# A change to a kernel

A Trainium2 kernel in raw Bass for eight cores. Each change is traced through the code before it is run; then its result is given, and at the end why.

## The inputs

From the reference program:

~~~python
D_MODEL = 1024
BATCH = 16
SEQ = 2048
DEPTH = 1
SB_HEADS = 8
SB_HEAD_DIM = 64
MLA_HEADS = 8
MLA_NOPE_DIM = 64
MLA_ROPE_DIM = 32
MLA_V_DIM = 64
Q_LORA_RANK = 384
KV_LORA_RANK = 256
D_FF = 2816
CONV_WIDTH = 3
BLOCK_Q = 128
ROPE_BASE = 10000.0
EPS = 1e-6
SB_WIDTH = SB_HEADS * SB_HEAD_DIM
MLA_WIDTH = MLA_HEADS * MLA_V_DIM
MIX_WIDTH = SB_WIDTH + MLA_WIDTH
IN_COLS = 3 * SB_WIDTH + Q_LORA_RANK + KV_LORA_RANK + MLA_ROPE_DIM
MLA_QK_DIM = MLA_NOPE_DIM + MLA_ROPE_DIM
def setup_inputs(seed: int = 0) -> dict:
    key = jax.random.key(seed)
    ks = jax.random.split(key, 20)
    f32 = jnp.float32
    def nrm(k, shape, fan_in):
        return jax.random.normal(k, shape, f32) * (fan_in ** -0.5)
    def gain(k, shape):
        return 1.0 + 0.02 * jax.random.normal(k, shape, f32)
    x = jax.random.normal(ks[0], (BATCH, SEQ, D_MODEL), f32)
    offset = jax.random.randint(ks[1], (BATCH, 1), 0, 1024, dtype=jnp.int32)
    positions = (jnp.arange(SEQ, dtype=jnp.int32)[None, :] + offset).astype(jnp.int32)
    return {
        "x": x,
        "positions": positions,
        "g_mix": gain(ks[2], (DEPTH, D_MODEL)),
        "w_in": nrm(ks[3], (DEPTH, D_MODEL, IN_COLS), D_MODEL),
        "g_cq": gain(ks[4], (DEPTH, Q_LORA_RANK)),
        "w_uq": nrm(ks[5], (DEPTH, Q_LORA_RANK, MLA_HEADS * MLA_QK_DIM), Q_LORA_RANK),
        "g_ckv": gain(ks[6], (DEPTH, KV_LORA_RANK)),
        "w_ukv": nrm(ks[7], (DEPTH, KV_LORA_RANK, MLA_HEADS * (MLA_NOPE_DIM + MLA_V_DIM)), KV_LORA_RANK),
        "g_sb_out": gain(ks[8], (DEPTH, SB_WIDTH)),
        "g_mla_out": gain(ks[9], (DEPTH, MLA_WIDTH)),
        "w_out": nrm(ks[10], (DEPTH, MIX_WIDTH, D_MODEL), MIX_WIDTH),
        "g_ffn": gain(ks[11], (DEPTH, D_MODEL)),
        "w_up": nrm(ks[12], (DEPTH, D_MODEL, 2 * D_FF), D_MODEL),
        "conv_w": nrm(ks[13], (DEPTH, CONV_WIDTH, 2 * D_FF), CONV_WIDTH),
        "conv_b": 0.01 * jax.random.normal(ks[14], (DEPTH, 2 * D_FF), f32),
        "w_down": nrm(ks[15], (DEPTH, D_FF, D_MODEL), D_FF),
        "g_final": gain(ks[16], (D_MODEL,)),
    }
~~~

## The kernel

This version passes the check below. Parts that the changes do not touch are left out, as marked.

~~~python
import contextlib
import math
import numpy as np
import ml_dtypes
import concourse.bass as bass
import concourse.mybir as mybir
from concourse.bass_utils import run_bass_kernel_spmd
F32 = mybir.dt.float32
BF16 = mybir.dt.bfloat16
I32 = mybir.dt.int32
U8 = mybir.dt.uint8
AF = mybir.ActivationFunctionType
ALU = mybir.AluOpType
D = 1024
NCORES = 8
EPS = 1e-6
DFF = 2816
NJ = DFF // 128
SB_SCALE = 64 ** -0.5
MLA_SCALE = 96 ** -0.5
TWO_PI = 2.0 * math.pi
CW1 = 6.28125
CW2 = TWO_PI - CW1
PI_SAFE = 3.1415925
WSLOTS = 6
WCOLS = 8 * 256
class Arena:
    def __init__(self, ap, limit):
        self.ap, self.off, self.limit = ap, 0, limit
    def take(self, shape, dt):
        esz = {F32: 4, BF16: 2, I32: 4}[dt]
        free = 1
        for s in shape[1:]:
            free *= s
        nbytes = (free * esz + 31) // 32 * 32
        assert self.off + nbytes <= self.limit, ("arena overflow", self.off, nbytes, self.limit)
        v = self.ap[:, self.off:self.off + free * esz].bitcast(dt)
        self.off += nbytes
        if len(shape) == 3:
            v = v.rearrange("p (a b) -> p a b", a=shape[1])
        elif len(shape) == 4:
            v = v.rearrange("p (a b c) -> p a b c", a=shape[1], b=shape[2])
        return v
class Banks:
    def __init__(self):
        self.taken = [0] * 8
        self.filled = [0] * 8
        self.at = {}
    def use(self, key, bank, takers=1):
        self.filled[bank] += 1
        before = self.taken[bank]
        self.taken[bank] += takers
        self.at[key] = (bank, before, self.filled[bank], self.taken[bank])
class Tally:
    def __init__(self):
        self.n, self.at = 0, {}
    def add(self, key):
        self.n += 1
        self.at[key] = self.n
def build_program(S, NSEQ):
    NB = S // 128
    NT = S // 512
    NU = NSEQ * NT
    assert S % 512 == 0
    nc = bass.Bass("TRN2", target_bir_lowering=False, dynamic_dma_scratch_size=2048)
    def din(name, shape, dt):
        return nc.dram_tensor(name, list(shape), dt, kind="ExternalInput").ap()
    def scratch(name, shape):
        return nc.dram_tensor(name, list(shape), BF16).ap()
# ... lines 70 to 87 left out
    out_d = nc.dram_tensor("out", [NSEQ, S, D], F32, kind="ExternalOutput").ap()
# ... lines 89 to 91 left out
    WC = {"ca": 8 * 208, "cb": 2048, "in": 2048, "uq": 3 * 384, "ukv": 2 * 1024, "out": 2048, "up": 2048}
    def wcols(group, row):
        if group == "dn":
            return 6 * 256 if row % 3 == 2 else WCOLS
        return WC[group]
# ... lines 97 to 100 left out
    def sb_pieces(T):
        return [(pair, hh, kb, max(0, (kb - 4 * T) * 128))
                for pair in range(4) for kb in range(4 * T + 3, -1, -1) for hh in range(2)]
    def ml_pieces(T):
        return [(h, kb, max(0, (kb - 4 * T) * 128)) for h in range(8) for kb in range(4 * T + 3, -1, -1)]
    SBP = [sb_pieces(T) for T in range(NT)]
    MLP = [ml_pieces(T) for T in range(NT)]
    def lags(t, n, k):
        return [t - lag if 0 <= t - lag < n else None for lag in range(k)]
    COST = {"tr": 480, "c": 2240, "ctr": 300, "qk": 1720, "v": 1760, "mA": 920, "mC": 480, "otr": 480,
            "op": 1760, "htr": 480, "ug": 1720, "uv": 1720, "dn": 2400, "norm": 500, "on": 500, "hn": 500, "en": 500, "mB": 500}
    def y_mp(u):
        st = [] if 0 <= u < NU else [("none", -1, 0)] * 25
        for t in range(8 + 2 if 0 <= u < NU else 0):
            if 0 <= t - 1 < 8:
                st.append(("mB", u, t - 1))
            if 0 <= t - 2 < 8:
                st.append(("mC", u, t - 2))
            if t < 8:
                st.append(("mA", u, t))
        return st + [("mstore", u, 0)]
    def y_up(u):
        st = []
        for j in range(NJ + 1):
            if j < NJ:
                st.append(("ug", u, j))
            if j:
                st.append(("cv", u, j - 1))
            if j < NJ:
                st += [("uv", u, j), ("cg", u, j)]
            if j:
                st.append(("gt", u, j - 1))
        return st
    def y_dense(u):
        n, p, d = u + 1, u - 1, u - 2
        m = u if u else -1
        st = [("xload", n, 0), ("xload", n, 1), ("mA", m, 0), ("qn", n, 0), ("dn", d, 0), ("mB", m, 0), ("mA", m, 1), ("norm", n, 0),
              ("xload", n, 2), ("qn", n, 1), ("dn", d, 1), ("mB", m, 1), ("mC", m, 0), ("mA", m, 2), ("tr", n, 0), ("norm", n, 1),
              ("xload", n, 3), ("qn", n, 2), ("mB", m, 2), ("mC", m, 1), ("mA", m, 3), ("dn", d, 2), ("norm", n, 2), ("mB", m, 3),
              ("mC", m, 2), ("mA", m, 4), ("tr", n, 1), ("qn", n, 3), ("mB", m, 4), ("mC", m, 3), ("mA", m, 5), ("dn", d, 3),
              ("norm", n, 3), ("mB", m, 5), ("mC", m, 4), ("mA", m, 6), ("tr", n, 2), ("mB", m, 6), ("mC", m, 5), ("mA", m, 7),
              ("tr", n, 3), ("mB", m, 7), ("mC", m, 6), ("mC", m, 7), ("mstore", m, 0)]
        st += [("dn", d, 4), ("dn", d, 5), ("dn", d, 6), ("dn", d, 7), ("dn", d, 8), ("c", n, 0), ("dn", d, 9), ("c", n, 1), ("ctr", n, 0),
               ("dn", d, 10), ("c", n, 2), ("ctr", n, 1), ("dn", d, 11), ("c", n, 3), ("ctr", n, 2), ("krope", n, 0), ("qo", p, 0),
               ("on", p, 0), ("ctr", n, 3), ("dn", d, 12), ("dn", d, 13), ("qe", d, 0), ("dn", d, 14), ("en", d, 0), ("qe", d, 1),
               ("otr", p, 0), ("dn", d, 15), ("en", d, 1), ("qe", d, 2), ("qo", p, 1), ("en", d, 2), ("qe", d, 3), ("qk", n, 4),
               ("en", d, 3), ("on", p, 1), ("qo", p, 2)]
        st += [("xl", p, i) for i in range(4)]
        st += [("qk", n, 5), ("otr", p, 1), ("on", p, 2), ("qo", p, 3), ("qk", n, 6), ("otr", p, 2), ("on", p, 3), ("qk", n, 7),
               ("kstore", n, 0), ("op", p, 0), ("otr", p, 3), ("op", p, 1), ("qk", n, 0), ("op", p, 2), ("op", p, 3), ("qk", n, 1),
               ("op", p, 4), ("op", p, 5), ("qk", n, 2), ("qh", p, 0), ("op", p, 6), ("hn", p, 0), ("qh", p, 1), ("qk", n, 3),
               ("op", p, 7), ("htr", p, 0), ("hn", p, 1), ("qh", p, 2), ("v", n, 0), ("htr", p, 1), ("hn", p, 2), ("qh", p, 3), ("v", n, 1),
               ("htr", p, 2), ("hn", p, 3), ("v", n, 2), ("htr", p, 3), ("v", n, 3), ("vstore", n, 0)]
        return [it for it in st if 0 <= it[1] < NU]
    def y_tail():
        p, d = NU - 1, NU - 2
        st = [("dn", d, 0), ("qo", p, 0), ("dn", d, 1), ("qo", p, 1), ("on", p, 0), ("dn", d, 2), ("on", p, 1), ("otr", p, 0), ("dn", d, 3), ("qo", p, 2),
              ("otr", p, 1), ("dn", d, 4), ("on", p, 2), ("qo", p, 3), ("dn", d, 5), ("on", p, 3), ("otr", p, 2), ("dn", d, 6), ("otr", p, 3)]
        st += [("dn", d, i) for i in range(7, 14)]
        st += [("qe", d, 0), ("dn", d, 14), ("en", d, 0), ("xl", p, 0), ("qe", d, 1), ("dn", d, 15), ("en", d, 1), ("xl", p, 1), ("qe", d, 2),
               ("en", d, 2), ("xl", p, 2), ("qe", d, 3), ("en", d, 3), ("xl", p, 3)]
        st += [("op", p, i) for i in range(5)]
        st += [("qh", p, 0), ("op", p, 5), ("hn", p, 0), ("qh", p, 1), ("op", p, 6), ("htr", p, 0), ("hn", p, 1), ("qh", p, 2), ("op", p, 7),
               ("htr", p, 1), ("hn", p, 2), ("qh", p, 3), ("htr", p, 2), ("hn", p, 3), ("htr", p, 3)]
        last = [("dn", p, i) for i in range(13)]
        for i in range(4):
            last += [("qe", p, i), ("en", p, i)] + ([("dn", p, 13 + i)] if i < 3 else [])
        return st + y_up(p) + last
    def y_first():
        mp = y_mp(0)
        st = [("tab", 0, 0)] + [("xload", 0, i) for i in range(4)]
        st += [("qn", 0, 0), ("qn", 0, 1), ("norm", 0, 0), ("tr", 0, 0), ("norm", 0, 1), ("qn", 0, 2), ("tr", 0, 1),
               ("norm", 0, 2), ("qn", 0, 3), ("tr", 0, 2), ("norm", 0, 3), ("c", 0, 0), ("tr", 0, 3), ("c", 0, 1),
               ("ctr", 0, 0), ("c", 0, 2), ("ctr", 0, 1), ("c", 0, 3), ("ctr", 0, 2), ("qk", 0, 4), ("ctr", 0, 3),
               ("qk", 0, 5), ("krope", 0, 0), ("qk", 0, 6), ("qk", 0, 7), ("kstore", 0, 0)]
        st += [("v", 0, i) for i in range(4)] + [("vstore", 0, 0)] + mp[:3]
        for oc in range(4):
            st += [("qk", 0, oc)] + mp[3 + 5 * oc:8 + 5 * oc]
        return st + mp[23:]
    def woven(xs, ys):
        def placed(items, cost):
            total = sum(cost) or 1
            at, out = 0, []
            for it, c in zip(items, cost):
                out.append(((at + c / 2) / total, it))
                at += c
            return out
        px = placed(xs, [it[3] for it in xs])
        py = placed(ys, [COST.get(it[0], 1) for it in ys])
        return [it for _, it in sorted(px + py, key=lambda p: p[0])]
    def x_sb(u):
        p = SBP[u % NT]
        out = []
        for t in range(len(p) + 4):
            f = 512 - p[min(t, len(p) - 1)][3]
            out += [("sa", u, t, f), ("sb", u, t, 3 * f)]
        return out
    def x_ml(u):
        p = MLP[u % NT]
        out = []
        for t in range(len(p) + 2):
            f = 512 - p[min(t, len(p) - 1)][2]
            out += [("ma", u, t, f), ("mb", u, t, f)]
        return out
    ORDER = y_first()
    BEFORE = len(ORDER)
# ... lines 207 to 209 left out
    AFTER = len(ORDER)
    ORDER += y_tail()
    def on_scalar(kind, u, i):
        turn = {"mC": u, "qo": u + 1, "otr": u + 1, "qh": u + 1, "htr": u + 1}.get(kind, u - 1)
        light = turn < 0 or turn >= NU or turn % NT < 2
        return kind in ("c", "qe") or light and (kind in ("qn", "qo", "qh") or i % 2 == 0)
    RSTD = {"norm": "qn", "on": "qo", "hn": "qh", "en": "qe", "c": "c"}
# ... lines 217 to 220 left out
    TRN = {"norm": "tr", "on": "otr", "hn": "htr"}
# ... lines 222 to 227 left out
    def ybank(key, takers=1):
        nonlocal ny
        bank = 5 + ny % 3 if BEFORE <= place < AFTER else ny % 8
        if place < BEFORE:
            early[bank] = key
        bk.use(key, bank, takers)
        ny += 1
    def slab(item, group, row, end):
        slab_no.setdefault(item, []).append(len(slab_end))
        slab_end.append(end)
        slab_src.append((group, row))
    for place, it in enumerate(ORDER):
        kind, u, i = it[0], it[1], it[2]
        b, T = divmod(u, NT)
# ... lines 242 to 311 left out
                slab(it, "in", 4, (u, "v", 3))
                slab(it, "in", 5, (u, "v", 3))
            ybank((u, "v", i))
        elif kind == "mA":
            if i == 0:
                slab(it, "uq", 0, (u, "mq", 6))
                slab(it, "uq", 1, (u, "mq", 7))
                slab(it, "ukv", 0, (u, "mkv", 7))
            ybank((u, "mq", i))
            ybank((u, "mkv", i))
        elif kind == "mB":
            kcp_c.add((u, i))
        elif kind == "mC":
            ybank((u, "mtr", i))
        elif kind == "op":
            if i % 4 == 0:
                slab(it, "out", i // 2, (u, "op", i + 3))
                slab(it, "out", i // 2 + 1, (u, "op", i + 3))
            ybank((u, "op", i))
# ... lines 331 to 343 left out
    at = bk.at
    NW = len(slab_end)
# ... lines 346 to 351 left out
    with contextlib.ExitStack() as es:
        def sbt(name, shape, dt):
            return es.enter_context(nc.sbuf_tensor(name, list(shape), dt))
        def sem(name):
            return es.enter_context(nc.semaphore(name))
        ARENA_BYTES = 221 * 1024 + 512
        arena = Arena(sbt("arena", [128, ARENA_BYTES], U8), ARENA_BYTES)
# ... lines 359 to 364 left out
        cos_t = [arena.take([128, NB, 16], F32) for _ in range(NSEQ)]
        sin_t = [arena.take([128, NB, 16], F32) for _ in range(NSEQ)]
# ... lines 367 to 387 left out
        LKS = [arena.take([128, 512], BF16) for _ in range(4)]
# ... lines 389 to 393 left out
        vmst4 = vmst.rearrange("p h (a d) -> p h a d", a=4)
# ... lines 395 to 398 left out
        x1 = arena.take([128, 4, D], F32)
        hT = arena.take([128, 8, 512], BF16)
        hF = arena.take([128, 8, 512], BF16)
        xn = [arena.take([128, D], BF16) for _ in range(2)]
        cn = [arena.take([128, 640], BF16) for _ in range(2)]
        cT = arena.take([128, 5, 512], BF16)
        qtm = [arena.take([128, 4, 96], BF16) for _ in range(2)]
        ktm = [arena.take([128, 4, 96], BF16) for _ in range(2)]
        qr = arena.take([128, 4, 32], F32)
        rq = [arena.take([128, 4, 16], F32) for _ in range(4)]
        gT_flat = arena.take([128, NJ * 512], BF16)
        gT = gT_flat.rearrange("p (a b) -> p a b", a=NJ)
        cgv = [arena.take([128, 2, 514], F32) for _ in range(2)]
        cg, cv = ([t_[:, half, :] for t_ in cgv] for half in range(2))
        th = [arena.take([128, 512], F32) for _ in range(2)]
        junk = th[1].bitcast(BF16)
        hc = arena.take([128, 2 * NJ, 2], F32)
        rec = [arena.take([128, 4], F32) for _ in range(4)]
        tmp = gT_flat.bitcast(F32)
# ... lines 418 to 423 left out
        banks = [es.enter_context(nc.psum_tensor("pb%d" % i, [128, 512], F32)) for i in range(8)]
# ... lines 425 to 434 left out
        l_v = [sem("l_v%d" % i) for i in range(2)]
        l_xt = [sem("l_xt%d" % i) for i in range(2)]
        l_x1 = [sem("l_x1_%d" % i) for i in range(4)]
        st_k, st_v, st_km, st_vm = sem("st_k"), sem("st_v"), sem("st_km"), sem("st_vm")
        st_y = [sem("st_y%d" % i) for i in range(4)]
        s_act, s_dve = sem("s_act"), sem("s_dve")
        d_ms, d_msv, d_rs, d_krc, d_xn, d_kro = (sem(n) for n in ("d_ms", "d_msv", "d_rs", "d_krc", "d_xn", "d_kro"))
        d_trv, d_trig = sem("d_trv"), sem("d_trig")
        d_sp, d_lkz, d_lks, d_av = (sem(n) for n in ("d_sp", "d_lkz", "d_lks", "d_av"))
        d_qr, d_qtm, d_mcopy, d_kcp = (sem(n) for n in ("d_qr", "d_qtm", "d_mcopy", "d_kcp"))
        d_y = sem("d_y")
        d_lin, d_cg, d_cv, d_th, d_sg, d_gt, d_hc, d_hz = (
            sem(n) for n in ("d_lin", "d_cg", "d_cv", "d_th", "d_sg", "d_gt", "d_hc", "d_hz"))
        a_end = []
        n_av = 0
        for u, what, p in a_list:
            T = u % NT
            if what == "s":
                pair, hh, kb, ql = SBP[T][p]
# ... lines 454 to 460 left out
            else:
                a_end.append((full[at[end][0]], at[end][2]))
        def is_full(eng, key):
            i, _, n, _ = at[key]
            eng.wait_ge(full[i], n)
            return banks[i]
        def is_taken(eng, key):
            i, _, _, n = at[key]
            eng.wait_ge(free[i], n)
        def freed(key):
            return free[at[key][0]]
        def wait_sp(eng, u, p):
            eng.wait_ge(d_sp, sp_c.at[(u, p)])
        def wait_a(eng, u, what, p):
            is_taken(eng, (u, "c" if what == "s" else "mz", p))
        def wait_av(eng, k):
            if k >= 0:
                s, v = a_end[k]
                eng.wait_ge(s, v)
        def x_of(u, i):
            return xt[i % 2] if u else x1[:, i, :]
        def x_landed(eng, u, i):
            if u:
                eng.wait_ge(l_xt[i % 2], 16 * (2 * (u - 1) + i // 2 + 1))
            else:
                eng.wait_ge(l_x1[i], 16)
        def slots_free(done, nw):
            return nw < NW and (nw < WSLOTS or slab_end[nw - WSLOTS] in done)
        def slot_is_free(eng, nw):
            if nw >= WSLOTS:
                is_full(eng, slab_end[nw - WSLOTS])
                old = slab_src[nw - WSLOTS]
                if first[old] == nw - WSLOTS:
                    eng.wait_ge(st_w[nw % WSLOTS], 16 * sum(1 for n in first.values() if n % WSLOTS == nw % WSLOTS and n < nw))
        def slab_landed(eng, n):
            casts = sum(1 for m in first.values() if m % WSLOTS == n % WSLOTS and m <= n)
            if first[slab_src[n]] == n:
                eng.wait_ge(l_c[n % WSLOTS], 16 * casts)
            else:
                eng.wait_ge(l_w[n % WSLOTS], 16 * (n // WSLOTS + 1 - casts))
        def ends_of(it):
            kind, u, i = it[0], it[1], it[2]
            if kind == "c":
                return [(u, "ca", i), (u, "cb", i)]
            if kind == "mA":
                return [(u, "mq", i), (u, "mkv", i)]
            return [(u, kind, i)]
        def wait_conv(eng, u, j, half):
            b, T = divmod(u, NT)
            if T:
                eng.wait_ge((d_cg, d_cv)[half], (b * (NT - 1) + T - 1) * NJ + j + 1)
            else:
                is_taken(eng, (u, ("ug", "uv")[half], j))
        class Own:
            def __init__(self, eng, sem_):
                self.eng, self.sem, self.n = eng, sem_, 0
            def settle(self, ins):
                ins.then_inc(self.sem)
                self.n += 1
                self.eng.wait_ge(self.sem, self.n)
        def tensor_program(pe):
            pe.wait_ge(k_cbf, 16)
            def fill(key):
                i, n, _, _ = at[key]
                if n:
                    pe.wait_ge(free[i], n)
                return banks[i]
            def landed(it):
                for n in slab_no.get(it, []):
                    slab_landed(pe, n)
            def wv(n, rows, cols):
                return wsl[n % WSLOTS][:, 0:rows * cols].rearrange("p (a b) -> p a b", a=rows)
            for it in ORDER:
# ... lines 534 to 667 left out
                elif kind == "mA":
# ... lines 669 to 674 left out
                    for kc in range(3):
                        ins = pe.matmul(pq[:, 0:384], lhsT=cT[:, kc, blk * 128:(blk + 1) * 128], rhs=wq[g][:, kc, :], start=(kc == 0), stop=(kc == 2))
                    ins.then_inc(full[at[(u, "mq", i)][0]])
                    for kc in range(2):
                        ins = pe.matmul(pkv[:, :], lhsT=cT[:, 3 + kc, blk * 128:(blk + 1) * 128], rhs=wkv[:, kc, g * 512:(g + 1) * 512], start=(kc == 0), stop=(kc == 1))
                    ins.then_inc(full[at[(u, "mkv", i)][0]])
                elif kind == "mC":
                    key = (u, "mtr", i)
                    ptr = fill(key)[:].bitcast(BF16)
                    pe.wait_ge(d_qtm, u * 8 + i + 1)
                    pe.wait_ge(d_mcopy, u * 8 + i + 1)
                    pe.wait_ge(d_kcp, kcp_c.at[(u, i)])
                    for hl in range(4):
                        pe.transpose(ptr[0:96, hl * 128:(hl + 1) * 128], qtm[i % 2][:, hl, :], ident)
                    for hl in range(4):
                        ins = pe.transpose(ptr[0:96, (4 + hl) * 128:(5 + hl) * 128], ktm[i % 2][:, hl, :], ident)
                    ins.then_inc(full[at[key][0]])
                elif kind == "op":
                    half, blk = divmod(i, 4)
                    if blk == 0:
# ... lines 695 to 713 left out
                elif kind == "dn":
# ... lines 715 to 720 left out
                    for j in range(NJ):
                        ins = pe.matmul(p[:, 0:256], lhsT=gT[:, j, blk * 128:(blk + 1) * 128], rhs=wd[j // 8][:, j % 8, :], start=(j == 0), stop=(j == NJ - 1))
                    ins.then_inc(full[at[(u, "dn", i)][0]])
        def scalar_program(act):
            own = Own(act, s_act)
            squares = 0
            def square(**k):
                nonlocal squares
                if squares:
                    act.wait_ge(d_ms, squares)
                squares += 1
                return act.activation(func=AF.Square, **k)
            def rstd(k, t, w):
                if on_scalar(*k):
                    act.wait_ge(d_ms, ms_c.at[k])
                else:
                    act.wait_ge(d_msv, msv_c.at[k])
                own.settle(act.activation(out=t[:, w:2 * w], in_=t[:, 0:w], func=AF.Ln, bias=EPS))
                act.activation(out=t[:, 2 * w:3 * w], in_=t[:, w:2 * w], func=AF.Exp, scale=-0.5).then_inc(d_rs)
            def evac(key, dst, src, scale=None):
                is_full(act, key)
                if scale is None:
                    ins = act.activation(out=dst, in_=src, func=AF.Copy)
                else:
                    ins = act.activation(out=dst, in_=src, func=AF.Copy, scale=scale)
                ins.then_inc(freed(key))
            def evac_tr(key, dst, parts):
                p = banks[at[key][0]][:].bitcast(BF16)[:, 0:parts * 128]
                evac(key, dst, p.rearrange("p (a b) -> p a b", a=parts))
            for it in ORDER:
# ... lines 751 to 762 left out
                elif kind == "sb":
# ... lines 764 to 771 left out
                    if s1 is not None:
# ... lines 773 to 775 left out
                        if g >= 3:
                            u3, p3 = sb_list[g - 3]
                            is_full(act, (u3, "c", p3))
                            if (u3, p3) in lks_c.at:
                                act.wait_ge(d_lks, lks_c.at[(u3, p3)])
                        act.activation(out=sp_sb[g % 3][:, 0:n], in_=e_sb[g % 2][:, 0:n], func=AF.Ln, bias=1.0).then_inc(d_sp)
                elif kind == "ma":
                    ps = MLP[T]
                    s1 = lags(i, len(ps), 2)[1]
                    if s1 is not None:
# ... lines 786 to 788 left out
                        wait_av(act, k - 4)
                        act.activation(out=a_sb[k % 4][:, 0:n], in_=p[:, 0:n], func=AF.Exp, scale=MLA_SCALE).then_inc(freed((u, "mz", s1)))
                elif kind == "tab":
                    for which, dst in ((0, sin_t[i]), (1, cos_t[i])):
                        act.wait_ge(d_trv, 2 * i + which + 1)
                        act.activation(out=dst, in_=rt1, func=AF.Sin).then_inc(d_trig)
                elif kind == "qn" and on_scalar(kind, u, i):
                    n = xseq.at[(u, i)] - 1
# ... lines 797 to 811 left out
                elif kind == "c":
                    scs = sc[i % 2]
                    pa = is_full(act, (u, "ca", i))
                    if u:
                        act.wait_ge(d_kro, u)
                    act.activation(out=kr_tm[:, i, :], in_=pa[:, 384:416], func=AF.Copy).then_inc(d_krc)
                    square(out=junk[:, 0:384], in_=pa[:, 0:384], scale=384 ** -0.5, accum_out=scs[:, 0:1])
                    pb_ = is_full(act, (u, "cb", i))
                    act.activation(out=junk[:, 512:768], in_=pb_[:, 0:256], func=AF.Square, scale=256 ** -0.5, accum_out=scs[:, 1:2]).then_inc(d_ms)
                    rstd(("c", u, i), scs, 2)
                elif kind == "ctr" and on_scalar(kind, u, i):
# ... lines 823 to 835 left out
                elif kind == "mB":
                    blk, g = divmod(i, 2)
                    m = u * 8 + i
                    s = i % 2
                    qv = is_full(act, (u, "mq", i))[:, 0:384].rearrange("p (h d) -> p h d", h=4)
                    if m:
                        act.wait_ge(d_qtm, m)
                    act.activation(out=qr, in_=qv[:, :, 64:96], func=AF.Copy).then_inc(d_qr)
                    if i >= 2:
                        is_full(act, (u, "mtr", i - 2))
                    act.activation(out=qtm[s][:, :, 0:64], in_=qv[:, :, 0:64], func=AF.Copy).then_inc(freed((u, "mq", i)))
                    kvv = is_full(act, (u, "mkv", i))[:, :].rearrange("p (h d) -> p h d", h=4)
                    act.activation(out=ktm[s][:, :, 0:64], in_=kvv[:, :, 0:64], func=AF.Copy).then_inc(d_mcopy)
                elif kind == "mC" and on_scalar(kind, u, i):
                    blk, g = divmod(i, 2)
                    key = (u, "mtr", i)
                    is_full(act, key)
                    act.wait_ge(st_v, 16 * (u + 1))
                    act.wait_ge(st_k, 16 * (u + 1))
                    ptr = banks[at[key][0]][:].bitcast(BF16)
                    act.activation(out=Qm[0:96, g * 4:g * 4 + 4, blk * 128:(blk + 1) * 128], in_=ptr[0:96, 0:512].rearrange("p (a b) -> p a b", a=4), func=AF.Copy)
                    act.activation(out=kmst[0:96, g * 4:g * 4 + 4, blk * 128:(blk + 1) * 128], in_=ptr[0:96, 512:1024].rearrange("p (a b) -> p a b", a=4), func=AF.Copy).then_inc(freed(key))
                elif kind == "qo" and on_scalar(kind, u, i):
                    if i == 0:
# ... lines 860 to 866 left out
                    square(out=junk[:, 0:512], in_=o_sb[u % 2][:, i, :], scale=512 ** -0.5, accum_out=sos[:, 0:1])
                    act.activation(out=junk[:, 512:1024], in_=o_ml[:, i, :], func=AF.Square, scale=512 ** -0.5, accum_out=sos[:, 1:2]).then_inc(d_ms)
                elif kind == "otr" and on_scalar(kind, u, i):
                    evac_tr((u, "otr", i), oT[:, :, i * 128:(i + 1) * 128], 8)
# ... lines 871 to 876 left out
                elif kind in ("cg", "cv"):
# ... lines 878 to 884 left out
                    if u * NJ + i >= 2:
                        act.wait_ge(d_gt, u * NJ + i - 1)
                    act.activation(out=dst[:, 0:512], in_=p[:], func=AF.Identity, scale=cw[:, cj, 2:3], bias=cw[:, cj, 3:4]).then_inc(d_lin)
                elif kind == "gt":
                    wait_conv(act, u, i, 0)
# ... lines 890 to 895 left out
                    if u == NU - 1:
                        act.activation(out=th[i % 2], in_=cg[i % 2][:, 0:512], func=AF.Silu).then_inc(d_th)
                    else:
                        act.activation(out=th[i % 2], in_=cg[i % 2][:, 0:512], func=AF.Tanh, scale=0.5).then_inc(d_th)
                elif kind == "qe":
                    c = 64 + ((u * 4 + i) % 4) * 4
# ... lines 902 to 904 left out
        def vector_program(dve):
            own = Own(dve, s_dve)
            def evac(key, dst, src, scale=None):
                is_full(dve, key)
                if scale is None:
                    ins = dve.tensor_copy(dst, src)
                else:
                    ins = dve.tensor_scalar(out=dst, in0=src, scalar1=scale, scalar2=None, op0=ALU.mult)
                ins.then_inc(freed(key))
            def evac_tr(key, dst, parts):
                p = banks[at[key][0]][:].bitcast(BF16)[:, 0:parts * 128]
                evac(key, dst, p.rearrange("p (a b) -> p a b", a=parts))
            def mul(out, a, b_, op=ALU.mult):
                return dve.tensor_tensor(out=out, in0=a, in1=b_, op=op)
            def square(out, src, n, ms):
                return dve.scalar_tensor_tensor(out=out, in0=src, scalar=1.0 / n, in1=src, op0=ALU.mult, op1=ALU.mult, accum_out=ms)
            def xn_free(k):
                if xn_before[k] is not None:
                    is_full(dve, xn_before[k])
                return xn[xn_slot[k]]
            dve.wait_ge(k_gmix, 16)
            for it in ORDER:
# ... lines 927 to 943 left out
                elif kind == "sb":
                    ps = SBP[T]
                    s4 = lags(i, len(ps), 5)[4]
                    if s4 is not None and ps[s4][1] == 1 and ps[s4][2] == 0:
                        pair = ps[s4][0]
                        if u >= 2 and pair == 0:
                            dve.wait_ge(d_xn, xn_c.at[("on", u - 2, 3)])
                        evac((u, "o", pair), o_sb[u % 2][:, :, pair * 128:(pair + 1) * 128], banks[4][:].rearrange("p (a b) -> p a b", a=4))
                elif kind == "mb":
                    ps = MLP[T]
                    s2 = lags(i, len(ps), 3)[2]
                    if s2 is not None and ps[s2][1] == 0:
# ... lines 956 to 958 left out
                        if u >= 1 and h == 0:
                            dve.wait_ge(d_xn, xn_c.at[("on", u - 1, 3)])
                        rs = rec[h % 4]
                        own.settle(dve.reciprocal(rs, ov[:, :, 64]))
                        mul(o_ml[:, :, h * 64:(h + 1) * 64], ov[:, :, 0:64], rs.unsqueeze(2).to_broadcast([128, 4, 64])).then_inc(freed(key))
                elif kind == "tab":
                    if i == 0:
# ... lines 966 to 980 left out
                elif kind == "qn" and not on_scalar(kind, u, i):
                    n = xseq.at[(u, i)] - 1
                    c = (n % 8) * 4
                    x_landed(dve, u, i)
                    square(xn_free(("norm", u, i)), x_of(u, i), D, stat[:, c:c + 1]).then_inc(d_msv)
                elif kind == "norm":
                    n = xseq.at[(u, i)] - 1
                    c = (n % 8) * 4
                    dst = xn_free(it)
                    dve.wait_ge(d_rs, rs_c.at[("qn", u, i)])
                    if on_scalar("qn", u, i):
                        x_landed(dve, u, i)
# ... lines 993 to 995 left out
                elif kind == "c":
# ... lines 997 to 1003 left out
                    for nm, lo, hi, s_ in (("ca", 0, 384, 4), ("cb", 384, 640, 5)):
                        key = (u, nm, i)
                        p = is_full(dve, key)
                        ins = dve.scalar_tensor_tensor(out=cn[i % 2][:, lo:hi], in0=p[:, 0:hi - lo], scalar=scs[:, s_:s_ + 1],
                                                       in1=gcb[:, lo:hi], op0=ALU.mult, op1=ALU.mult)
                        ins.then_inc(freed(key))
                elif kind == "ctr" and not on_scalar(kind, u, i):
                    evac_tr((u, "ctr", i), cT[:, :, i * 128:(i + 1) * 128], 5)
                elif kind == "krope":
                    if T == 0:
                        dve.wait_ge(d_trig, 2 * (b + 1))
                    dve.wait_ge(d_krc, u * 4 + 4)
                    if u:
                        dve.wait_ge(d_kcp, kcp_c.at[(u - 1, 7)])
                    cs, sn = cos_t[b][:, 4 * T:4 * T + 4, :], sin_t[b][:, 4 * T:4 * T + 4, :]
                    x1v, x2v = kr_tm[:, :, 0:16], kr_tm[:, :, 16:32]
                    mul(rq[0], x1v, cs)
                    own.settle(mul(rq[1], x2v, sn))
                    mul(kro[:, :, 0:16], rq[0], rq[1], ALU.subtract)
                    mul(rq[2], x2v, cs)
                    own.settle(mul(rq[3], x1v, sn))
                    mul(kro[:, :, 16:32], rq[2], rq[3], ALU.add).then_inc(d_kro)
                elif kind == "qk":
                    key = (u, "qk", i)
# ... lines 1028 to 1033 left out
                            dve.wait_ge(st_km, 16 * u)
                        evac(key, kst[:, i - 4, :], p[:])
                elif kind == "v" and not on_scalar(kind, u, i):
                    key = (u, "v", i)
                    evac(key, vst[:, :, i * 128:(i + 1) * 128], banks[at[key][0]][:].rearrange("p (a b) -> p a b", a=4))
                elif kind == "mB":
                    blk, g = divmod(i, 2)
                    m = u * 8 + i
                    s = i % 2
                    cosb = cos_t[b][:, 4 * T + blk, :].unsqueeze(1).to_broadcast([128, 4, 16])
                    sinb = sin_t[b][:, 4 * T + blk, :].unsqueeze(1).to_broadcast([128, 4, 16])
                    dve.wait_ge(d_qr, m + 1)
                    if i >= 2:
                        is_full(dve, (u, "mtr", i - 2))
                    mul(rq[0], qr[:, :, 0:16], cosb)
                    own.settle(mul(rq[1], qr[:, :, 16:32], sinb))
                    mul(qtm[s][:, :, 64:80], rq[0], rq[1], ALU.subtract)
                    mul(rq[2], qr[:, :, 16:32], cosb)
                    own.settle(mul(rq[3], qr[:, :, 0:16], sinb))
                    mul(qtm[s][:, :, 80:96], rq[2], rq[3], ALU.add).then_inc(d_qtm)
                    key = (u, "mkv", i)
                    if i == 0:
                        dve.wait_ge(k_vone, 1)
                        if u:
                            dve.wait_ge(st_vm, 16 * u)
                    dve.wait_ge(d_mcopy, m + 1)
                    kvv = banks[at[key][0]][:, :].rearrange("p (h d) -> p h d", h=4)
                    dve.tensor_copy(vmst4[:, g * 4:g * 4 + 4, blk, 0:64], kvv[:, :, 64:128]).then_inc(freed(key))
                elif kind == "mC" and not on_scalar(kind, u, i):
                    blk, g = divmod(i, 2)
                    key = (u, "mtr", i)
                    is_full(dve, key)
                    dve.wait_ge(st_v, 16 * (u + 1))
                    dve.wait_ge(st_k, 16 * (u + 1))
                    ptr = banks[at[key][0]][:].bitcast(BF16)
                    dve.tensor_copy(Qm[0:96, g * 4:g * 4 + 4, blk * 128:(blk + 1) * 128], ptr[0:96, 0:512].rearrange("p (a b) -> p a b", a=4))
                    dve.tensor_copy(kmst[0:96, g * 4:g * 4 + 4, blk * 128:(blk + 1) * 128], ptr[0:96, 512:1024].rearrange("p (a b) -> p a b", a=4)).then_inc(freed(key))
                elif kind == "qo" and not on_scalar(kind, u, i):
                    if i == 0:
# ... lines 1073 to 1079 left out
                elif kind == "on":
# ... lines 1081 to 1083 left out
                    dst = xn_free(it)
                    dve.wait_ge(d_rs, rs_c.at[("qo", u, i)])
                    for half, src in ((0, o_sb[u % 2]), (1, o_ml)):
                        ins = dve.scalar_tensor_tensor(out=dst[:, half * 512:(half + 1) * 512], in0=src[:, i, :], scalar=sos[:, 4 + half:5 + half],
# ... lines 1088 to 1091 left out
                elif kind == "op":
                    half, blk = divmod(i, 4)
                    key = (u, "op", i)
                    if half == 0:
                        dve.wait_ge(l_x1[blk], 16 * (u + 1))
                    p = is_full(dve, key)
                    xs = x1[:, blk, half * 512:(half + 1) * 512]
                    mul(xs, p[:], xs, ALU.add).then_inc(freed(key))
                elif kind == "qh" and not on_scalar(kind, u, i):
                    c = 32 + ((u * 4 + i) % 4) * 4
                    is_taken(dve, (u, "op", 4 + i))
                    square(xn_free(("hn", u, i)), x1[:, i, :], D, stat[:, c:c + 1]).then_inc(d_msv)
                elif kind == "hn":
                    n = u * 4 + i
# ... lines 1106 to 1108 left out
                    dst = xn_free(it)
                    dve.wait_ge(d_rs, rs_c.at[("qh", u, i)])
                    dve.scalar_tensor_tensor(out=dst, in0=x1[:, i, :], scalar=stat[:, c + 2:c + 3], in1=gffn, op0=ALU.mult, op1=ALU.mult).then_inc(d_xn)
                elif kind == "htr" and not on_scalar(kind, u, i):
                    evac_tr((u, "htr", i), hF[:, :, i * 128:(i + 1) * 128], 8)
                elif kind in ("cg", "cv"):
# ... lines 1115 to 1124 left out
                    ins = dve.scalar_tensor_tensor(out=dst[:, 2:514], in0=p[:], scalar=w0, in1=dst[:, 2:514], op0=ALU.mult, op1=ALU.add)
                    ins.then_inc(freed(key))
                    if T:
                        is_taken(dve, key)
# ... lines 1129 to 1151 left out
            def weights():
                nonlocal nw
                while slots_free(done, nw):
                    group, row = slab_src[nw]
                    if first[(group, row)] == nw:
                        slot_is_free(pool, nw)
                        pool.dma_start(out=wsl[nw % WSLOTS][:, 0:wcols(group, row)], in_=W32[group][row * 128:(row + 1) * 128, 0:wcols(group, row)]).then_inc(l_c[nw % WSLOTS], 16)
                    nw += 1
# ... lines 1160 to 1206 left out
        def sync_program(sp):
            known, done = set(), set()
            nw = 0
            def weights():
                nonlocal nw
                while slots_free(done, nw):
                    group, row = slab_src[nw]
                    if first[(group, row)] != nw:
                        if group not in known:
                            for slot, n in last_store[group].items():
                                sp.wait_ge(st_w[slot], 16 * n)
                            known.add(group)
                        slot_is_free(sp, nw)
                        sp.dma_start(out=wsl[nw % WSLOTS][:, 0:wcols(group, row)], in_=W16[group][row * 128:(row + 1) * 128, 0:wcols(group, row)]).then_inc(l_w[nw % WSLOTS], 16)
                    nw += 1
            def keep(it):
                for n in slab_no.get(it, []):
                    group, row = slab_src[n]
                    if first[(group, row)] == n:
                        slab_landed(sp, n)
                        sp.dma_start(out=W16[group][row * 128:(row + 1) * 128, 0:wcols(group, row)], in_=wsl[n % WSLOTS][:, 0:wcols(group, row)]).then_inc(st_w[n % WSLOTS], 16)
            def load_kv(u, what, i):
# ... lines 1229 to 1232 left out
                L = 512 * (T + 1)
# ... lines 1234 to 1245 left out
            def kv_after(u, what, i):
                seq = [("s", k) for k in range(4)] + [("m", k) for k in range(8)]
                n = u * 12 + seq.index((what, i)) + 2
                if n < NU * 12:
                    u2, k = divmod(n, 12)
                    load_kv(u2, *seq[k])
# ... lines 1252 to 1331 left out
    def slabs(w, cols):
        k, n = w.shape
        return np.ascontiguousarray(w.reshape(k // 128, 128, n // cols, cols).transpose(2, 1, 0, 3).reshape(n // cols * 128, k // 128 * cols))
# ... lines 1335 to 1350 left out
    def bc(v):
        return np.ascontiguousarray(np.broadcast_to(np.asarray(v, f32)[None, :], (128, v.shape[0])))
# ... lines 1353 to 1381 left out
_PROG_CACHE = {}
def kernel(**inputs):
    x = np.asarray(inputs["x"], np.float32)
    pos = np.asarray(inputs["positions"], np.int32)
    B, S, _ = x.shape
# ... lines 1387 to 1389 left out
    key = (S, nseq)
    if key not in _PROG_CACHE:
        _PROG_CACHE[key] = build_program(S, nseq)
    nc = _PROG_CACHE[key]
    NB = S // 128
# ... lines 1395 to 1405 left out
~~~

## The check

Each version is built for the chip and then run in the instruction-level simulator with its race detector on. The run must end, and the outputs must be finite and agree with the reference within bounds. A version can fail by a data race, a semaphore race, a deadlock, NaN or inf, wrong values, a read of memory that it has not written, or a refusal by the build. The simulator fills memory that was never written with NaN and refuses most reads of bytes that still belong to an earlier tile.

## Change 1, to the kernel above

~~~diff
--- before.py
+++ after.py
@@ -133,23 +133,22 @@
         return st
     def y_dense(u):
         n, p, d = u + 1, u - 1, u - 2
-        m = u if u else -1
-        st = [("xload", n, 0), ("xload", n, 1), ("mA", m, 0), ("qn", n, 0), ("dn", d, 0), ("mB", m, 0), ("mA", m, 1), ("norm", n, 0),
-              ("xload", n, 2), ("qn", n, 1), ("dn", d, 1), ("mB", m, 1), ("mC", m, 0), ("mA", m, 2), ("tr", n, 0), ("norm", n, 1),
-              ("xload", n, 3), ("qn", n, 2), ("mB", m, 2), ("mC", m, 1), ("mA", m, 3), ("dn", d, 2), ("norm", n, 2), ("mB", m, 3),
-              ("mC", m, 2), ("mA", m, 4), ("tr", n, 1), ("qn", n, 3), ("mB", m, 4), ("mC", m, 3), ("mA", m, 5), ("dn", d, 3),
-              ("norm", n, 3), ("mB", m, 5), ("mC", m, 4), ("mA", m, 6), ("tr", n, 2), ("mB", m, 6), ("mC", m, 5), ("mA", m, 7),
-              ("tr", n, 3), ("mB", m, 7), ("mC", m, 6), ("mC", m, 7), ("mstore", m, 0)]
-        st += [("dn", d, 4), ("dn", d, 5), ("dn", d, 6), ("dn", d, 7), ("dn", d, 8), ("c", n, 0), ("dn", d, 9), ("c", n, 1), ("ctr", n, 0),
-               ("dn", d, 10), ("c", n, 2), ("ctr", n, 1), ("dn", d, 11), ("c", n, 3), ("ctr", n, 2), ("krope", n, 0), ("qo", p, 0),
-               ("on", p, 0), ("ctr", n, 3), ("dn", d, 12), ("dn", d, 13), ("qe", d, 0), ("dn", d, 14), ("en", d, 0), ("qe", d, 1),
-               ("otr", p, 0), ("dn", d, 15), ("en", d, 1), ("qe", d, 2), ("qo", p, 1), ("en", d, 2), ("qe", d, 3), ("qk", n, 4),
-               ("en", d, 3), ("on", p, 1), ("qo", p, 2)]
+        mp = y_mp(u if u else -1)
+        st = [("xload", n, 0), ("xload", n, 1)] + mp[:3] + [("dn", d, 0)] + mp[3:9] + [("dn", d, 1)] + mp[9:15]
+        st += [("dn", d, 2)] + mp[15:] + [("dn", d, 3)]
+        st += [("qn", n, 0), ("dn", d, 4), ("qn", n, 1), ("norm", n, 0), ("xload", n, 2), ("dn", d, 5), ("tr", n, 0),
+               ("norm", n, 1), ("xload", n, 3), ("dn", d, 6), ("qn", n, 2), ("tr", n, 1), ("dn", d, 7), ("qn", n, 3),
+               ("norm", n, 2), ("dn", d, 8), ("tr", n, 2), ("dn", d, 9), ("norm", n, 3), ("dn", d, 10),
+               ("tr", n, 3), ("dn", d, 11), ("dn", d, 12), ("dn", d, 13), ("qe", d, 0), ("c", n, 0), ("dn", d, 14),
+               ("en", d, 0), ("qe", d, 1), ("c", n, 1), ("ctr", n, 0), ("dn", d, 15), ("en", d, 1), ("qe", d, 2),
+               ("c", n, 2), ("ctr", n, 1), ("en", d, 2), ("qe", d, 3), ("c", n, 3), ("ctr", n, 2), ("en", d, 3)]
         st += [("xl", p, i) for i in range(4)]
-        st += [("qk", n, 5), ("otr", p, 1), ("on", p, 2), ("qo", p, 3), ("qk", n, 6), ("otr", p, 2), ("on", p, 3), ("qk", n, 7),
-               ("kstore", n, 0), ("op", p, 0), ("otr", p, 3), ("op", p, 1), ("qk", n, 0), ("op", p, 2), ("op", p, 3), ("qk", n, 1),
-               ("op", p, 4), ("op", p, 5), ("qk", n, 2), ("qh", p, 0), ("op", p, 6), ("hn", p, 0), ("qh", p, 1), ("qk", n, 3),
-               ("op", p, 7), ("htr", p, 0), ("hn", p, 1), ("qh", p, 2), ("v", n, 0), ("htr", p, 1), ("hn", p, 2), ("qh", p, 3), ("v", n, 1),
+        st += [("qo", p, 0), ("qk", n, 4), ("ctr", n, 3), ("on", p, 0), ("qo", p, 1), ("qk", n, 5), ("otr", p, 0),
+               ("krope", n, 0), ("on", p, 1), ("qo", p, 2), ("qk", n, 6), ("otr", p, 1), ("qk", n, 7), ("kstore", n, 0),
+               ("on", p, 2), ("qo", p, 3), ("op", p, 0), ("otr", p, 2), ("qk", n, 0), ("on", p, 3), ("op", p, 1),
+               ("otr", p, 3), ("qk", n, 1), ("op", p, 2), ("op", p, 3), ("op", p, 4), ("qk", n, 2), ("op", p, 5),
+               ("qh", p, 0), ("qk", n, 3), ("op", p, 6), ("hn", p, 0), ("qh", p, 1), ("op", p, 7), ("htr", p, 0),
+               ("hn", p, 1), ("qh", p, 2), ("v", n, 0), ("htr", p, 1), ("hn", p, 2), ("qh", p, 3), ("v", n, 1),
                ("htr", p, 2), ("hn", p, 3), ("v", n, 2), ("htr", p, 3), ("v", n, 3), ("vstore", n, 0)]
         return [it for it in st if 0 <= it[1] < NU]
     def y_tail():
@@ -405,7 +404,10 @@
         qtm = [arena.take([128, 4, 96], BF16) for _ in range(2)]
         ktm = [arena.take([128, 4, 96], BF16) for _ in range(2)]
         qr = arena.take([128, 4, 32], F32)
-        rq = [arena.take([128, 4, 16], F32) for _ in range(4)]
+        rp = [arena.take([128, 4, 32], F32) for _ in range(2)]
+        rq = [rp[k // 2][:, :, k % 2 * 16:k % 2 * 16 + 16] for k in range(4)]
+        rp4 = [t_.rearrange("p h (t d) -> p h t d", t=2) for t_ in rp]
+        qr4 = qr.rearrange("p h (t d) -> p h t d", t=2)
         gT_flat = arena.take([128, NJ * 512], BF16)
         gT = gT_flat.rearrange("p (a b) -> p a b", a=NJ)
         cgv = [arena.take([128, 2, 514], F32) for _ in range(2)]
@@ -441,7 +443,7 @@
         d_ms, d_msv, d_rs, d_krc, d_xn, d_kro = (sem(n) for n in ("d_ms", "d_msv", "d_rs", "d_krc", "d_xn", "d_kro"))
         d_trv, d_trig = sem("d_trv"), sem("d_trig")
         d_sp, d_lkz, d_lks, d_av = (sem(n) for n in ("d_sp", "d_lkz", "d_lks", "d_av"))
-        d_qr, d_qtm, d_mcopy, d_kcp = (sem(n) for n in ("d_qr", "d_qtm", "d_mcopy", "d_kcp"))
+        d_qr, d_qtm, d_kcp = (sem(n) for n in ("d_qr", "d_qtm", "d_kcp"))
         d_y = sem("d_y")
         d_lin, d_cg, d_cv, d_th, d_sg, d_gt, d_hc, d_hz = (
             sem(n) for n in ("d_lin", "d_cg", "d_cv", "d_th", "d_sg", "d_gt", "d_hc", "d_hz"))
@@ -682,7 +684,8 @@
                     key = (u, "mtr", i)
                     ptr = fill(key)[:].bitcast(BF16)
                     pe.wait_ge(d_qtm, u * 8 + i + 1)
-                    pe.wait_ge(d_mcopy, u * 8 + i + 1)
+                    is_taken(pe, (u, "mkv", i))
+                    is_taken(pe, (u, "mq", i))
                     pe.wait_ge(d_kcp, kcp_c.at[(u, i)])
                     for hl in range(4):
                         pe.transpose(ptr[0:96, hl * 128:(hl + 1) * 128], qtm[i % 2][:, hl, :], ident)
@@ -844,8 +847,6 @@
                     if i >= 2:
                         is_full(act, (u, "mtr", i - 2))
                     act.activation(out=qtm[s][:, :, 0:64], in_=qv[:, :, 0:64], func=AF.Copy).then_inc(freed((u, "mq", i)))
-                    kvv = is_full(act, (u, "mkv", i))[:, :].rearrange("p (h d) -> p h d", h=4)
-                    act.activation(out=ktm[s][:, :, 0:64], in_=kvv[:, :, 0:64], func=AF.Copy).then_inc(d_mcopy)
                 elif kind == "mC" and on_scalar(kind, u, i):
                     blk, g = divmod(i, 2)
                     key = (u, "mtr", i)
@@ -1015,6 +1016,7 @@
                     dve.wait_ge(d_krc, u * 4 + 4)
                     if u:
                         dve.wait_ge(d_kcp, kcp_c.at[(u - 1, 7)])
+                        dve.wait_ge(d_qtm, 8 * u)
                     cs, sn = cos_t[b][:, 4 * T:4 * T + 4, :], sin_t[b][:, 4 * T:4 * T + 4, :]
                     x1v, x2v = kr_tm[:, :, 0:16], kr_tm[:, :, 16:32]
                     mul(rq[0], x1v, cs)
@@ -1040,25 +1042,26 @@
                     blk, g = divmod(i, 2)
                     m = u * 8 + i
                     s = i % 2
-                    cosb = cos_t[b][:, 4 * T + blk, :].unsqueeze(1).to_broadcast([128, 4, 16])
-                    sinb = sin_t[b][:, 4 * T + blk, :].unsqueeze(1).to_broadcast([128, 4, 16])
-                    dve.wait_ge(d_qr, m + 1)
-                    if i >= 2:
-                        is_full(dve, (u, "mtr", i - 2))
-                    mul(rq[0], qr[:, :, 0:16], cosb)
-                    own.settle(mul(rq[1], qr[:, :, 16:32], sinb))
-                    mul(qtm[s][:, :, 64:80], rq[0], rq[1], ALU.subtract)
-                    mul(rq[2], qr[:, :, 16:32], cosb)
-                    own.settle(mul(rq[3], qr[:, :, 0:16], sinb))
-                    mul(qtm[s][:, :, 80:96], rq[2], rq[3], ALU.add).then_inc(d_qtm)
                     key = (u, "mkv", i)
+                    kvv = is_full(dve, key)[:, :].rearrange("p (h d) -> p h d", h=4)
                     if i == 0:
                         dve.wait_ge(k_vone, 1)
                         if u:
                             dve.wait_ge(st_vm, 16 * u)
-                    dve.wait_ge(d_mcopy, m + 1)
-                    kvv = banks[at[key][0]][:, :].rearrange("p (h d) -> p h d", h=4)
-                    dve.tensor_copy(vmst4[:, g * 4:g * 4 + 4, blk, 0:64], kvv[:, :, 64:128]).then_inc(freed(key))
+                    if i >= 2:
+                        is_full(dve, (u, "mtr", i - 2))
+                    dve.tensor_copy(vmst4[:, g * 4:g * 4 + 4, blk, 0:64], kvv[:, :, 64:128])
+                    dve.tensor_copy(ktm[s][:, :, 0:64], kvv[:, :, 0:64]).then_inc(freed(key))
+                    cosb = cos_t[b][:, 4 * T + blk, :].unsqueeze(1).unsqueeze(1).to_broadcast([128, 4, 2, 16])
+                    sinb = sin_t[b][:, 4 * T + blk, :].unsqueeze(1).unsqueeze(1).to_broadcast([128, 4, 2, 16])
+                    dve.wait_ge(d_qr, m + 1)
+                    dve.wait_ge(d_kro, u + 1)
+                    if m:
+                        dve.wait_ge(d_qtm, m)
+                    mul(rp4[0], qr4, cosb)
+                    own.settle(mul(rp4[1], qr4, sinb))
+                    mul(qtm[s][:, :, 64:80], rp[0][:, :, 0:16], rp[1][:, :, 16:32], ALU.subtract)
+                    mul(qtm[s][:, :, 80:96], rp[0][:, :, 16:32], rp[1][:, :, 0:16], ALU.add).then_inc(d_qtm)
                 elif kind == "mC" and not on_scalar(kind, u, i):
                     blk, g = divmod(i, 2)
                     key = (u, "mtr", i)
~~~

### Trace

1. Hunks, in order.
 - `y_dense`: the `m` items come from `y_mp`; dn, qn, c, ctr, krope, qo and en move. This alters bank rotation, slab order and every per-engine order.
 - Arena: four `rq` tiles become two `rp` tiles of [128,4,32] F32, with views `rq`, `rp4`, `qr4`.
 - `d_mcopy` is dropped.
 - PE mC: the `d_mcopy` wait becomes `is_taken` on mkv and mq.
 - ACT mB: the ktm copy is removed.
 - DVE krope: adds a wait on `d_qtm` for 8u.
 - DVE mB: vmst and ktm copies go first, then four-dimensional rope products; one settle fewer.

2. `y_mp(u)` lengths. t=0 gives mA0; t=1 gives mB0, mA1; t=2..7 give three each; t=8 gives mB7, mC6; t=9 gives mC7. That is 24 items, then mstore. So `mp[:3]` is mA0, mB0, mA1; `mp[3:9]` is mB1, mC0, mA2, mB2, mC1, mA3. For u=0 the argument is -1: 25 "none" items and an mstore carry -1, and `if 0 <= it[1] < NU` removes them. Unit 0's items are already in `y_first`. No item is lost: dn 0–15, qe 0–3, en, c, ctr, qk 0–7, v, op and the norm families each appear once.

3. Could the three rotating y banks lock? Take a start at bank 5: mq0=5, mkv0=6, mq1=7, mkv1=5, dn0=6, mtr0=7. mkv1 needs mq0 freed, by ACT mB0. dn0 needs mkv0 freed, by DVE mB0. mtr0 needs mq1 freed, by ACT mB1, whose `act.wait_ge(d_qtm, m)` needs only DVE mB0. All these come earlier in ORDER. At mB2, `is_full(... "mtr", i - 2)` needs mC0, which precedes mB2. At the end, mC7 needs only mB7.

4. c against dn and en: c0 takes two banks, dn14 the third, c1 the two of c0. c1's fill therefore waits for DVE c0, which needs ACT c0's rstd. Between them lie qe0, en0, qe1; block 0's last dn is dn12 and block 1's is dn13, both earlier. qe2 follows dn14 and qe3 follows dn15. The `sc[i % 2]` reuse at c2 is behind c1's fill, hence behind c0's release. No cycle.

5. xn slots alternate. qn2 may need tr0: the order is norm0, tr0, norm1, qn2. qn3 may need tr1: tr1 precedes it. qo2 needs otr0, qo3 needs otr1, qh2 needs htr0, qh3 needs htr1; each precedes. qh0 needs op4 taken and qh1 needs op5; op5 stands just before qh0. op0 stands after otr0 and op1 after otr1 and otr2. xload 2 follows norm 0 and xload 3 follows norm 1, so the `xt[i % 2]` reuse keeps its order.

6. Slabs: six slots. mA's three and dn0's three coexist; dn4's three need ends mq6, mq7, mkv7, and dn4 follows all of `mp`. c's three replace dn8's, ended by dn11; qk4's slab needs dn15, which precedes it. Slots open in time. `load_kv` and parts of `sync_program` are left out; mstore falls at about 22% of the dense cost (15200+9600 of about 112400), well before the pairs whose end calls for the MLA loads.

7. Space: `rq` was 4×256 = 1024 bytes; `rp` is 2×512 = 1024. The arena does not grow.

8. Aliasing: `rq[0]`, `rq[1]` are the halves of `rp[0]`; `rq[2]`, `rq[3]` of `rp[1]`. In krope these are four disjoint regions, each sum behind a settle. Can krope(n) overwrite products that mB still reads? `dve.wait_ge(d_qtm, 8 * u)` with u=n: for n=1 that is 8, all of unit 0's mB items, run earlier. Can mB(u,0) overwrite what krope(u) reads? `dve.wait_ge(d_kro, u + 1)`: krope(u) precedes, in `y_first` for u=0 and in the previous dense part otherwise. Between mB items, `dve.wait_ge(d_qtm, m)` waits for the last reader. All satisfiable by earlier DVE work.

9. Arithmetic: `rp[0]` = [x1·cos, x2·cos], `rp[1]` = [x1·sin, x2·sin]. Columns 64:80 get x1·cos − x2·sin; 80:96 get x2·cos + x1·sin. Correct. The settle sits on the second product; is the first complete? The Trainium skill's PSUM page gives VectorE a strict FIFO queue and completion-fired increments, so the second's increment follows the first.

10. Operand form: `cosb` is [128,16] unsqueezed twice and broadcast to [128,4,2,16]: three free dims with steps 0, 0, 1. The skill's page on DVE scalar operands and state gives tensor_tensor three 3-D patterns, and its SBUF page counts partitions apart from element steps. Three free dims fit. Every operand starts at partition 0.

11. ktm columns 0:64 now come from DVE. Overwrite of a block PE still transposes? For i≥2, `is_full(dve, (u, "mtr", i - 2))` now stands before the copy. For i=0,1 the DVE has waited for mkv(u,i) full; PE issues those matmuls after the previous unit's transposes, and the same skill page says PSUM writes land in issue order and matmuls complete in program order. Pool's columns 64:96 are disjoint; Pool's own lines are left out.

12. Does PE see finished data? mkv has one taker; `free` rises on the ktm copy. mq's `free` rises on ACT's qtm copy of 0:64. `d_qtm` covers 64:96, `d_kcp` the Pool part. All four pieces are waited for. vmst is written before ktm on DVE, so an mkv release also follows vmst in queue order, which protects mstore.

13. Removed waits: `d_mcopy` once kept ACT and DVE off the mkv bank together. ACT no longer reads that bank. ACT's mq bank differs from mkv's. ACT's qr rewrite keeps its `d_qtm` wait, and the products read qr before that increment. All printed uses of `d_mcopy` are removed.

14. Other carry-overs: ctr(n) writes cT only after PE passes mA(u); krope(n) still waits for kcp(n-1,7); qk 4 still waits st_km after mstore; xl follows en3. `junk` shares `th[1]`: the first c now comes after dn13, so gT work is finished.

15. Weighing: no fault found on the printed lines. The riskiest new access is the DVE write of `ktm[s]` columns 0:64 against PE's transposes; the moved `is_full(dve, (u, "mtr", i - 2))` closes it, with `is_taken(pe, (u, "mkv", i))` for the other direction. Remaining doubt lies in the hidden Pool and sync lines under the new order. Forecast: the version should pass.

Verdict before the run: it passes the check (chance of passing: 85 in 100).

### Result

The version passed the check. It also gave the right result on a Trainium2 chip.

## Why change 1 passed

A near version failed with a data race:

~~~text
PsumBankConflict: PSUM bank conflict (core 0): DVE READ(pb1) and the earlier Activation READ(pb1) both use PSUM bank 1, partitions 0-31, and nothing orders them: the earlier instruction is Activation instruction #45 and engine DVE is only synchronized with Activation instructions through #39.
Prior Instruction I-24476 : ACT Activation out=[dt.bfloat16@arena_set+93120:[[113408, 128], [96, 4], [1, 64]]] in=[dt.float32@pb1_set:[[512, 128], [128, 4], [1, 64]], 0, 1, 0] func=ActivationFunctionType.Copy  update:S[free1]++1
[cut]
~~~

From that version to this one:

~~~diff
--- before.py
+++ after.py
@@ -318,5 +318,5 @@
                 slab(it, "ukv", 0, (u, "mkv", 7))
             ybank((u, "mq", i))
-            ybank((u, "mkv", i), 2)
+            ybank((u, "mkv", i))
         elif kind == "mB":
             kcp_c.add((u, i))
@@ -848,6 +848,4 @@
                         is_full(act, (u, "mtr", i - 2))
                     act.activation(out=qtm[s][:, :, 0:64], in_=qv[:, :, 0:64], func=AF.Copy).then_inc(freed((u, "mq", i)))
-                    kvv = is_full(act, (u, "mkv", i))[:, :].rearrange("p (h d) -> p h d", h=4)
-                    act.activation(out=ktm[s][:, :, 0:64], in_=kvv[:, :, 0:64], func=AF.Copy).then_inc(freed((u, "mkv", i)))
                 elif kind == "mC" and on_scalar(kind, u, i):
                     blk, g = divmod(i, 2)
@@ -1019,4 +1017,5 @@
                     if u:
                         dve.wait_ge(d_kcp, kcp_c.at[(u - 1, 7)])
+                        dve.wait_ge(d_qtm, 8 * u)
                     cs, sn = cos_t[b][:, 4 * T:4 * T + 4, :], sin_t[b][:, 4 * T:4 * T + 4, :]
                     x1v, x2v = kr_tm[:, :, 0:16], kr_tm[:, :, 16:32]
@@ -1050,10 +1049,14 @@
                         if u:
                             dve.wait_ge(st_vm, 16 * u)
-                    dve.tensor_copy(vmst4[:, g * 4:g * 4 + 4, blk, 0:64], kvv[:, :, 64:128]).then_inc(freed(key))
+                    if i >= 2:
+                        is_full(dve, (u, "mtr", i - 2))
+                    dve.tensor_copy(vmst4[:, g * 4:g * 4 + 4, blk, 0:64], kvv[:, :, 64:128])
+                    dve.tensor_copy(ktm[s][:, :, 0:64], kvv[:, :, 0:64]).then_inc(freed(key))
                     cosb = cos_t[b][:, 4 * T + blk, :].unsqueeze(1).unsqueeze(1).to_broadcast([128, 4, 2, 16])
                     sinb = sin_t[b][:, 4 * T + blk, :].unsqueeze(1).unsqueeze(1).to_broadcast([128, 4, 2, 16])
                     dve.wait_ge(d_qr, m + 1)
-                    if i >= 2:
-                        is_full(dve, (u, "mtr", i - 2))
+                    dve.wait_ge(d_kro, u + 1)
+                    if m:
+                        dve.wait_ge(d_qtm, m)
                     mul(rp4[0], qr4, cosb)
                     own.settle(mul(rp4[1], qr4, sinb))
~~~

Item `i` of `mB` needs two reads of the one PSUM bank that holds `mkv`: of each head's 128 columns, 0:64 for `ktm` and 64:128 for `vmst4`. The rule, from the PSUM skill page and applied by the message, is that two engines may not use one bank and 32-partition quadrant together, read against read included.

In the passing kernel ACT made the first copy and DVE the second, and `dve.wait_ge(d_mcopy, m + 1)` kept them apart. The near version dropped that separation. It used `ybank((u, "mkv", i), 2)`, and ACT's `ktm` copy and DVE's `vmst4` copy each incremented `freed`. Both waited for the bank to be full, and neither waited for the other's read, so nothing ordered the two.

The message fits. The prior instruction I-24476 is an Activation Copy whose input steps `[128, 4], [1, 64]`, whose output steps `[96, 4], [1, 64]`, and which increments `free1`: the removed `ktm` line. The message is cut before the DVE instruction. On the printed lines it is the `vmst4` copy, which is DVE's only read of that bank before both takers have freed it.

This version gives both reads to DVE: `dve.tensor_copy(ktm[s][:, :, 0:64], kvv[:, :, 0:64]).then_inc(freed(key))` follows the `vmst4` copy, and the bank has one taker. The added waits on `d_qtm` and `d_kro` guard the rope products; DVE itself raises both counts, so they order no ACT read of this bank. `is_full(dve, (u, "mtr", i - 2))` now precedes the new `ktm` write, and PE waits by `is_taken(pe, (u, "mkv", i))`.

The trace in hindsight. The forecast was right. Step 13 decided it: "ACT no longer reads that bank". Step 15 ranked the `ktm` write against the transposes as riskiest; the near run broke on the bank instead, though step 13 had closed it.

Step 4, "Between them lie qe0, en0, qe1": `("qe", d, 0)` stands before `("c", n, 0)`; between c0 and c1 lie dn14, en0 and qe1. Step 6, "15200+9600": mstore is the end of `mp[15:]`, before dn3, so three dn count: 15200+7200 = 22400 of 112400, about 20%.

Step 6's "c's three" slabs, its MLA-load timing, step 5's alternating slots and step 11's Pool columns rested on left-out lines. The pass shows that no fault came of them in the simulator, and the chip run gave the right result; neither run proves each of those claims.

To carry over. When a change removes a semaphore between two engines that read one PSUM bank, check that both reads end up on one engine or stay ordered; that both wait for the bank to be full does not order them.
